# A change to a kernel

A Trainium2 kernel in Tile. Each change is traced through the code before it is run; then its result is given, and at the end why.

## The inputs

From the reference program:

~~~python
D_MODEL = 1024
BATCH = 1
SEQ = 512
DEPTH = 2
N_A = max(1, DEPTH // 2)
N_B = DEPTH - N_A
HGRN_HEADS = 8
HGRN_DK = D_MODEL // HGRN_HEADS
HGRN_DV = D_MODEL // HGRN_HEADS
HGRN_FDIM = HGRN_HEADS * HGRN_DK
HGRN_CHUNK = 16
SB_HEADS = 8
SB_HEAD_DIM = 128
SB_DIM = SB_HEADS * SB_HEAD_DIM
SB_QBLOCK = 128
PEER_HEADS = 4
PEER_NKEYS = 128
PEER_N = PEER_NKEYS * PEER_NKEYS
PEER_DK = 256
PEER_TOPK = 16
PEER_TOKEN_BLOCK = 128
NORM_EPS = 1e-6
DEPTH_2 = 1
H_A = 4
DK_A = 128
DV_A = 128
W_A = H_A * DV_A
CONV_W = 4
CHUNK = 64
H_B = 4
R_KV = 128
DV_B = 128
W_B = H_B * DV_B
H_IDX = 8
D_IDX = 64
TOPK_MAX = 256
Q_BLOCK = 128
N_BUCKETS = 32
MAX_EXACT = 16
MAX_DIST = 128
EPS = 1e-6
SPLITS = (3 * W_A, W_A, H_A, H_A, H_B * R_KV, R_KV, W_B, H_IDX * D_IDX, D_IDX, H_IDX)
SPLIT_OFFSETS = (3072 // 2, 2048, 2052, 2056, 2568, 2696, 3208, 3720, 3784)
D_IN = 3792
_drawn_inputs = setup_inputs
def setup_inputs(seed=0):
    out = dict(first_inputs(seed))
    for name, value in second_inputs(seed + 1).items():
        if name != "x":
            out[name + "_2"] = value
    return out
def setup_inputs(seed=0):
    import zlib
    import numpy as np
    out = dict(_drawn_inputs(seed))
    spreads = {}
    factors = {'norm_mix_g': 5.547,
     'norm_ffn_g': 11.333,
     'hgrn_lb_logits': 3.596,
     'hgrn_onorm_g': 7.281,
     'kv_ada_b': 5.399,
     'kv_norm_g': 7.911,
     'final_norm_g': 2.695,
     'b_ada_2': 4.402,
     'g_gdn_2': 27.914,
     'g_kv_2': 8.0,
     'rel_bias_2': 2.828,
     'g_post_2': 10.834}
    for name, (base, spread) in spreads.items():
        noise = np.random.default_rng([zlib.crc32(name.encode()), seed]).standard_normal(out[name].shape)
        drawn = base * np.exp(spread * noise) if base else spread * noise
        out[name] = __import__('jax').numpy.asarray(drawn.astype(out[name].dtype))
    for name, factor in factors.items():
        out[name] = (out[name] * factor).astype(out[name].dtype)
    return out
~~~

## The kernel

This version passes the check below. Parts that the changes do not touch are left out, as marked.

~~~python
import math
from contextlib import ExitStack
import numpy as np
import concourse.bass as bass
import concourse.tile as tile
from concourse import mybir
from concourse._compat import with_exitstack
F = mybir.dt.float32
BF = mybir.dt.bfloat16
I32 = mybir.dt.int32
U32 = mybir.dt.uint32
AF = mybir.ActivationFunctionType
OP = mybir.AluOpType
AX = mybir.AxisListType
PSUM = bass.MemoryType.PSUM
DRAM = bass.MemoryType.DRAM
D = 1024
KC = 8
NB = 4
EPS = 1e-6
NEG = -1e30
MARK = -3e38
GATHER_BUFS = 8
SPREAD = 1.05
UNITS = {(0, 0): 186, (0, 2): 224, (1, 0): 220, (1, 2): 430}
ADA_PACE = 1
W_BUFS = 4
ARENA = 56 * 256
PE_SLOTS = {(0, 0): 16, (0, 1): 16, (0, 2): 24, (0, 3): 24, (1, 0): 24, (1, 1): 24, (1, 2): 16, (1, 3): 16}
def constants():
    i = np.arange(128)
    r, c = i[:, None], i[None, :]
    f = lambda m: np.asarray(m, np.float32)
    one = np.ones((128, 128), np.float32)
    parts = [
        ("ident", f(r == c)),
        ("anti", f(r + c == 127)),
        ("ones", one),
        ("ntri", -f(r >= c)),
        ("nones", -one),
        ("before", f(r < c)),
    ]
    same = lambda n: (r // n) == (c // n)
    parts.append(("hg0", f(same(16) & (r <= c))))
    for lv, m in enumerate((16, 32, 64)):
        parts.append((f"hg{lv + 1}", f(same(2 * m) & (r % (2 * m) < m) & (c % (2 * m) >= m))))
    parts.append(("tri64", f(same(64) & (r <= c))))
    parts.append(("same64", f(same(64))))
    for lv, m in enumerate((1, 2, 4, 8, 16, 32)):
        parts.append((f"inv{lv}", f(same(2 * m) & (r % (2 * m) < m) & (c % (2 * m) >= m))))
    parts.append(("negm", np.where(c <= r, 0.0, NEG).astype(np.float32)))
    parts.append(("nafter", np.where(r >= c, NEG, 0.0).astype(np.float32)))
    parts.append(("scan", np.tile(f(np.arange(512) % 16 != 0), (128, 1))))
    parts.append(("iota", np.tile(f(np.arange(16)), (128, 1))))
    parts = dict(parts)
    at, cols = {}, 0
    order = ["ident", "ones", "iota", "hg0", "hg1", "hg2", "hg3", "scan", "ntri", "nones", "before", "nafter", "anti", "tri64",
             "same64", "inv0", "inv1", "inv2", "inv3", "inv4", "inv5", "negm"]
    for n in order:
        at[n] = (cols, parts[n].shape[1])
        cols += parts[n].shape[1]
    main = np.ascontiguousarray(np.concatenate([parts[n] for n in order], 1))
    n = np.maximum(np.arange(640) - 127, 0)
    nf = np.maximum(n, 1).astype(np.float32)
    large = 16 + (np.log(nf / np.float32(16)) / np.float32(math.log(8.0)) * np.float32(16)).astype(np.int32)
    bucket = np.where(n < 16, n, np.minimum(large, 31))
    onehot = f(np.arange(32)[:, None] == bucket[None, :])
    return main, at, np.ascontiguousarray(onehot)
def interleave(*gens):
    live = list(gens)
    while live:
        for g in list(live):
            try:
                yield next(g)
            except StopIteration:
                live.remove(g)
def run(g):
    for _ in g:
        pass
@with_exitstack
def kernel_body(ctx: ExitStack, tc: tile.TileContext, a, at, out, dump=None, stop=None):
    nc = tc.nc
    ctx.enter_context(tc.manual_schedule(engines={mybir.EngineType.SP}))
    sb = ctx.enter_context(tc.tile_pool(name="sb", bufs=1))
    ps = ctx.enter_context(tc.tile_pool(name="ps", bufs=1, space=PSUM))
    dr = ctx.enter_context(tc.tile_pool(name="dr", bufs=1, space=DRAM))
    V, A, T, G, SP = nc.vector, nc.scalar, nc.tensor, nc.gpsimd, nc.sync
    def S(name, shape, dt=F, bufs=1, tag=None):
        if dump is not None:
            n = int(np.prod(shape[1:])) * (2 if dt == BF else 4)
            o = dump.get(tag or name, (0, 0))
            dump[tag or name] = (max(o[0], n), max(o[1], bufs))
        return sb.tile(list(shape), dt, name=name, tag=tag or name, bufs=bufs)
    def t2():
        return S("t2", [128, 512], bufs=10)
    def s1(n=1):
        return S("s1", [128, n], bufs=16, tag="s1" if n == 1 else f"s{n}")
    def mmt():
        return ps.tile([128, 512], F, name="mm", bufs=2)
    def axt():
        return ps.tile([128, 512], F, name="ax", bufs=2)
    def pot():
        return ps.tile([128, 512], F, name="po", bufs=2)
    LNEXP, SIGM, GELU = "natural_log_exp_and_others", "sigmoid_and_others", "gelu_and_others"
    SETS = {AF.Exp: LNEXP, AF.Ln: LNEXP, AF.Sigmoid: SIGM, AF.Gelu: GELU}
    table = {"set": None, "load": None, "ops": []}
    after = mybir.DependencyInfo(mybir.DependencyClass.NoSync, mybir.DependencyReason.DATA)
    def act(out_, in_, fn, **kw):
        s = SETS.get(fn)
        if s and table["set"] != s:
            ld = A.preload_act_table_set(s)
            for i in table["ops"]:
                tc.add_manual_dep(ld.ins, i.ins.name, after, reason="table")
            table.update(set=s, load=ld, ops=[])
        i = A.activation(out_, in_, fn, **kw)
        if s:
            tc.add_manual_dep(i.ins, table["load"].ins.name, after, reason="table")
            table["ops"].append(i)
    def mm(o, lhsT, rhs, start=True, stop=True, **kw):
        T.matmul(o, lhsT, rhs, start=start, stop=stop, **kw)
    def tt(o, x, y, op):
        V.tensor_tensor(o, x, y, op=op)
    def ts(o, x, s, op, s2=None, op2=None):
        if op2 is None:
            V.tensor_scalar(o, x, s, None, op0=op)
        else:
            V.tensor_scalar(o, x, s, s2, op0=op, op1=op2)
    def stt(o, x, s, y, op, op2, **kw):
        V.scalar_tensor_tensor(o, x, s, y, op0=op, op1=op2, **kw)
    def four(p):
        return p.rearrange("p (a b) -> p a b", a=4)
    def each(m):
        return m.unsqueeze(1).to_broadcast([128, 4, 128])
    def b3(ap, n):
        return ap.unsqueeze(2).to_broadcast([ap.shape[0], ap.shape[1], n])
    def piece(name, i):
        o, n = at["pieces"][name][i]
        t = S("w", [128, KC, 256], bufs=W_BUFS)[:, :, :n]
        SP.dma_start(t, a[name][o:o + 128 * KC * n].rearrange("(p k n) -> p k n", p=128, k=KC))
        return t
    arena = S("arena", [128, ARENA])
    def AR(kb, *shape, dt=F):
        o, n = int(kb * 256), int(np.prod(shape))
        assert o + n <= ARENA, (kb, shape)
        v = arena[:, o:o + n]
        if dt != F:
            v = v.bitcast(dt)
        if len(shape) == 2:
            v = v.rearrange("p (a b) -> p a b", a=shape[0])
        elif len(shape) == 3:
            v = v.rearrange("p (a b c) -> p a b c", a=shape[0], b=shape[1])
        return v
    C = {}
    def load_constants(names, dst, q):
        c0 = at[names[0]][0]
        c1 = sum(at[names[-1]])
        q.dma_start(dst[:, :c1 - c0], a["cst"][:, c0:c1])
        for n in names:
            o, w = at[n]
            C[n] = dst[:, o - c0:o - c0 + w]
    eps = S("eps", [128, 1])
    one = S("one", [128, 1])
    H = [S(f"h{b}", [128, D]) for b in range(NB)]
# ... lines 164 to 166 left out
    SP.dma_start(cols, a["vec"])
    load_constants(["ident", "ones", "iota"], S("cst", [128, 272]), A)
    ident = C["ident"]
    SP.dma_start(H[0], x_rows[0:128])
    vecs = {n: cols[:, o:o + w] for n, (o, w) in at["vecs"].items()}
    def rms(src, n, scale=None):
        junk = S("junk", [128, D], BF)
        ss = s1()
        act(junk[:, :n], src, AF.Square, accum_out=ss)
        ln = s1()
        act(ln, ss, AF.Ln, scale=1.0 / n, bias=eps)
        r = s1()
        act(r, ln, AF.Exp, scale=-0.5)
        return r
    def norm_T(src, ga, sh, dst, t0):
        r = rms(src, D)
        dg = S("dg", [128, 128], bufs=4)
        ts(dg, ident, r, OP.mult)
        yield
        for half in range(2):
            p = mmt()
            for j in range(4):
                k = 4 * half + j
                mm(p[:, j * 128:(j + 1) * 128], src[:, k * 128:(k + 1) * 128], dg)
            for j in range(4):
                k = 4 * half + j
                act(dst[:, k, t0:t0 + 128], p[:, j * 128:(j + 1) * 128], AF.Identity,
                    scale=ga[:, k:k + 1], bias=sh[:, k:k + 1])
            yield
    def projT(p, w, c0, n, xT, Tn):
        for k in range(KC):
            mm(p[:n, :Tn], w[:, k, c0:c0 + n], xT[:, k, :Tn], k == 0, k == KC - 1)
    def proj(p, w, n, xT, t0):
        for k in range(KC):
            mm(p[:, :n], xT[:, k, t0:t0 + 128], w[:, k, :n], k == 0, k == KC - 1)
    def residual(w, xT, blks, gate):
        ws = [piece(w, q) for q in range(4)]
        for i, b in enumerate(blks):
            for half in range(2):
# ... lines 206 to 213 left out
                yield
    def ada(cact, name, i, bias, dst):
        acc = S("acc", [128, D], bufs=2)
        for k in range(KC):
# ... lines 218 to 228 left out
        yield
    def spread(cols, dst):
        for half in range(2):
            p = axt()
            for j in range(4):
                dg = S("dg", [128, 128], bufs=4)
                ts(dg, ident, cols[:, 4 * half + j:4 * half + j + 1], OP.mult)
                mm(p[:, j * 128:(j + 1) * 128], C["ones"], dg)
            A.copy(dst[:, half * 512:half * 512 + 512], p)
            yield
    mods = {}
    def gain(dst, g, scale):
        stt(dst, scale, 1.0, g, OP.add, OP.mult)
    states = AR(16, 8, 128)
    scm = [AR(20 + 2 * i, 4, 128) for i in range(2)]
    turn = {}
    def rot(name, kb, each, n, *shape):
        i = turn[name] = (turn.get(name, -1) + 1) % n
        return AR(kb + i * each, *shape)
    def hgrn_proj(hp, hT, got):
        w = piece("hgrn_w_in", 8 + hp)
        vn = rot("vn", 24, 2, 2, 2, 256)
# ... lines 251 to 266 left out
        sq, sg = t2(), t2()
# ... lines 268 to 277 left out
    def hgrn_pair(d, blks, og):
# ... lines 279 to 348 left out
        sq, rn = kk, lf
# ... lines 350 to 358 left out
        yield
    def hgrn(blks, hT, og):
        got = []
        yield from hgrn_proj(0, hT, got)
        for hp in range(4):
            now, nxt = got, []
            gens = [hgrn_pair(d, blks, og) for d in now]
            if hp < 3:
                gens.append(hgrn_proj(hp + 1, hT, nxt))
            yield from interleave(*gens)
            got = nxt
    def norm_blocks(blks, ga, sh, dst):
        for i, b in enumerate(blks):
            yield from norm_T(H[b], ga, sh, dst, i * 128)
    skT = {}
    def load_subkeys(l):
        skT[l] = S("skT", [128, 8, 128])
        A.dma_start(skT[l], a["peer_subkeys"][l])
    routed = {}
    def top16(src, w, best, idx):
        V.max(best[:, 0:8], src)
        V.max_index(idx[:, 0:8], best[:, 0:8], src)
        V.match_replace(w, best[:, 0:8], src, MARK)
        V.max(best[:, 8:16], w)
        V.max_index(idx[:, 8:16], best[:, 8:16], w)
    def route_q(l, blks, xTs, qTs):
        ws = [piece("peer_w_q", 4 * l + q) for q in range(4)]
# ... lines 386 to 393 left out
    def natural(xT):
        xn = S("xn", [128, D], bufs=2)
        for half in range(2):
            p = axt()
            for j in range(4):
                T.transpose(p[:, j * 128:(j + 1) * 128], xT[:, 4 * half + j], ident)
            A.copy(xn[:, half * 512:half * 512 + 512], p)
            yield
        return xn
    def route_pick(l, b, qT, xT, kb):
# ... lines 404 to 406 left out
        for half in range(2):
# ... lines 408 to 423 left out
        flat = S("rl", [128, 4, 16], U32)
# ... lines 425 to 448 left out
        idx = S("idx", [128, 64], I32, bufs=2)
        tt(idx, ex, ef[:, 1], OP.add)
        gt = S("gt", [128, 4, 16], bufs=2)
        tt(gt, best, best[:, :, 0:1].to_broadcast([128, 4, 16]), OP.subtract)
        act(gt, gt, AF.Exp)
        yield
        sm = S("rsm", [128, 4])
        V.tensor_reduce(sm, gt, axis=AX.X, op=OP.add)
        V.reciprocal(sm, sm)
        tt(gt, gt, b3(sm, 16), OP.mult)
        routed[l, b] = (idx, gt.rearrange("p a b -> p (a b)"), xn)
        yield
    u_rows = a["peer_u"].rearrange("l n d -> (l n) d")
    v_rows = a["peer_v"].rearrange("l n d -> (l n) d")
    def gather(rows, idx, e):
        t = S("g", [128, D], bufs=GATHER_BUFS)
        G.indirect_dma_start(out=t, out_offset=None, in_=rows,
                             in_offset=bass.IndirectOffsetOnAxis(ap=idx[:, e:e + 1], axis=0))
        return t
    def peer(l, b, g2):
        idx, gt, xn = routed[l, b]
        npe = PE_SLOTS[l, b]
        on_pe = [((e + 1) * npe) // 64 > (e * npe) // 64 for e in range(64)]
        hid = S("hid", [128, 64], bufs=2)
        w = S("pw", [128, 64], bufs=2)
        junk = S("junkd", [128, D], BF)
        for e in range(64):
            t = gather(u_rows, idx, e)
            stt(junk, t, 1.0, xn, OP.mult, OP.mult, accum_out=hid[:, e:e + 1])
            if e % 32 == 31:
                g = slice(e - 31, e + 1)
                act(w[:, g], hid[:, g], AF.Gelu)
                tt(w[:, g], w[:, g], gt[:, g], OP.mult)
            yield
        acc = S("acc", [128, D], bufs=2)
        vp = ps.tile([128, D], F, name="vp", bufs=1) if npe else None
        first_d, first_p, left = True, True, npe
        for e in range(64):
            t = gather(v_rows, idx, e)
            if on_pe[e]:
                dg = S("dgv", [128, 128], bufs=4)
                act(dg, ident, AF.Copy, scale=w[:, e:e + 1])
                left -= 1
                for half in range(2):
                    sl = slice(half * 512, half * 512 + 512)
                    mm(vp[:, sl], dg, t[:, sl], first_p, left == 0)
                first_p = False
            elif first_d:
                ts(acc, t, w[:, e:e + 1], OP.mult)
                first_d = False
            else:
                stt(acc, t, w[:, e:e + 1], acc, OP.mult, OP.add)
            yield
        if npe:
            tt(acc, acc, vp, OP.add)
        tt(acc, acc, g2, OP.mult)
        tt(H[b], H[b], acc, OP.add)
    kT = AR(0, 8, 512)
    vN = AR(16, NB, D)
    def keys_values(blks, hT):
        n = len(blks)
        Tn = 128 * n
        c0 = blks[0] * 128
        for q in range(4):
            w = piece("kv_w", q)
            for jj in range(2):
                p = mmt()
                projT(p, w, jj * 128, 128, hT, Tn)
                A.copy(kT[:, 2 * q + jj, c0:c0 + Tn], p[:, :Tn])
                yield
        for half in range(2):
            ws = [piece("kv_w", 4 + 2 * half + q) for q in range(2)]
            for i, b in enumerate(blks):
                p = mmt()
                for q in range(2):
                    proj(p[:, q * 256:(q + 1) * 256], ws[q], 256, hT, i * 128)
                    yield
                A.copy(vN[:, b, half * 512:half * 512 + 512], p)
                yield
    def queries(blks, hT, qT):
        Tn = 128 * len(blks)
        for q in range(4):
            w = piece("sb_w_q", q)
            for jj in range(2):
                p = mmt()
                projT(p, w, jj * 128, 128, hT, Tn)
                act(qT[:, 2 * q + jj, :Tn], p[:, :Tn], AF.Copy, scale=128 ** -0.5)
                yield
    def stick_head(b, h, q, o):
        n = b + 1
        N = 128 * n
# ... lines 540 to 563 left out
        for j in range(n):
            mm(p[:, :128], vN[:, j, h * 128:(h + 1) * 128], l[:, j * 128:(j + 1) * 128], j == 0, j == n - 1)
        A.copy(o, p[:, :128])
        yield
    def stick(blks, qT, oT):
        for i, b in enumerate(blks):
            for h in range(0, 8, 2):
                c = slice(i * 128, i * 128 + 128)
                yield from interleave(*[stick_head(b, hh, qT[:, hh, c], oT[:, hh, c]) for hh in (h, h + 1)])
    sec = {}
    halo = S("halo", [128, 12, 3])
    gst, ikT, ckn, ckT = AR(0, 4, 128), AR(2, 512), AR(4, NB, 128), AR(6, 512)
    hT2, up, cv = AR(23, KC, 128), AR(27, 12, 131), AR(33.25, 12, 128)
    iqT, qbT, gz, zbs = AR(39.5, 4, 128), AR(41.5, 4, 128), AR(43.5, 4, 128), AR(45.5, 4, 128)
    def flat(t):
        return t.rearrange("p a b -> p (a b)")
    def second_setup():
        for nm, src, n in (("dtb", a["dt_bias_2"][0], 4), ("nea", a["a_log_2"][0], 4), ("gkv", a["g_kv_2"][0], 128)):
            t = S(nm, [128, n])
            A.dma_start(t, src.unsqueeze(0).to_broadcast([128, n]))
            sec[nm] = t
        act(sec["nea"], sec["nea"], AF.Exp)
        ts(sec["nea"], sec["nea"], -1.0, OP.mult)
        load_constants(["tri64", "same64", "inv0", "inv1", "inv2", "inv3", "inv4", "inv5", "negm"], AR(18, 1152), A)
        load_constants(["anti"], AR(24, 128), A)
        sec["wuv"] = AR(16, 4, 128)
        A.dma_start(sec["wuv"], a["w_uv_2"][0].rearrange("h r d -> r h d"))
        t = sec["fg"] = S("fg", [128, D], bufs=2, tag="acc")
        A.dma_start(t, a["final_norm_g"].unsqueeze(0).to_broadcast([128, D]))
        V.memset(gst, 0.0)
        V.memset(halo, 0.0)
        yield
        rel = S("rel", [32, 4])
        A.dma_start(rel, a["rel_bias_2"])
        oh = AR(26, 640)[:32]
        A.dma_start(oh, a["onehot"])
        row = AR(30, 640)[:4]
        for c0, c1 in ((0, 512), (512, 640)):
            p = axt()
            mm(p[:4, :c1 - c0], rel, oh[:, c0:c1])
            A.copy(row[:, c0:c1], p[:4, :c1 - c0])
        yield
        scr = dr.tile([4, 640], F, name="bscr")
        A.dma_start(scr, row)
        R = AR(34, 4, 512)
        for h in range(4):
            A.dma_start(R[:, h], bass.AP(tensor=scr.tensor, offset=scr.offset + h * 640, ap=[[1, 128], [1, 512]]))
        sec["bias"] = AR(8, 4, 512)
        yield
        for h in range(4):
            p = axt()
            for c in range(4):
                mm(p[:, c * 128:(c + 1) * 128], R[:, h, 384 - 128 * c:512 - 128 * c], C["anti"])
            A.copy(sec["bias"][:, h], p)
            yield
    def second_norm(b):
        r = rms(H[b], D)
        stt(H[b], H[b], r, sec["fg"], OP.mult, OP.mult)
        yield
        yield from norm_T(H[b], mods["A2nd"], mods["sh2nd"], hT2, 0)
    def second_index(b, d):
        c = slice(b * 128, b * 128 + 128)
        w = piece("w_in_2", 14)
        p = mmt()
        proj(p, w, 144, hT2, 0)
        nat = d["nat"] = S("nat", [128, 144])
        A.copy(nat, p[:, :144])
        yield
        w = piece("w_in_2", 15)
        p = mmt()
        projT(p, w, 0, 128, hT2, 128)
        A.copy(ikT[:, c], p[:, :128])
        yield
        p = mmt()
        for q in range(2):
            w = piece("w_in_2", 12 + q)
            for jj in range(2):
                j = 2 * q + jj
                projT(p[:, j * 128:(j + 1) * 128], w, jj * 128, 128, hT2, 128)
                yield
        A.copy(flat(iqT), p)
        r = rms(nat[:, 0:128], 128)
        stt(ckn[:, b, :], nat[:, 0:128], r, sec["gkv"], OP.mult, OP.mult)
        yield
        p = axt()
        T.transpose(p[:, :128], ckn[:, b, :], ident)
        A.copy(ckT[:, c], p[:, :128])
        yield
    def second_rest(b, d):
        for j in range(0, 12, 2):
            w = piece("w_in_2", j // 2)
            p = mmt()
            for jj in range(2):
                projT(p[:, jj * 128:(jj + 1) * 128], w, jj * 128, 128, hT2, 128)
                yield
            A.copy(up[:, j:j + 2, 3:131], p[:, :256].rearrange("p (a b) -> p a b", a=2))
            if j == 0:
                V.tensor_copy(up[:, :, 0:3], halo)
            for jj in range(2):
                cw = vecs["conv"]
                ts(cv[:, j + jj], up[:, j + jj, 0:128], cw[:, j + jj:j + jj + 1], OP.mult)
                for tap in range(1, 4):
                    i = 12 * tap + j + jj
                    stt(cv[:, j + jj], up[:, j + jj, tap:tap + 128], cw[:, i:i + 1], cv[:, j + jj], OP.mult, OP.add)
                yield
        V.tensor_copy(halo, up[:, :, 128:131])
        for dst, at_ in ((qbT, 8), (gz, 6), (zbs, 10)):
            p = mmt()
            for q in range(2):
                w = piece("w_in_2", at_ + q)
                for jj in range(2):
                    j = 2 * q + jj
                    projT(p[:, j * 128:(j + 1) * 128], w, jj * 128, 128, hT2, 128)
                    yield
            if dst is qbT:
                A.copy(flat(dst), p)
                sg = t2()
                act(sg[:, :4], d["nat"][:, 128:132], AF.Sigmoid)
                d["beta"] = S("beta", [128, 4])
                V.tensor_copy(d["beta"], sg[:, :4])
                for j in range(0, 12, 4):
                    x = cv[:, j:j + 4]
                    sg = t2()
                    act(sg, flat(x), AF.Sigmoid)
                    tt(flat(x), flat(x), sg, OP.mult)
            else:
                sg = t2()
                act(sg, p, AF.Sigmoid)
                if dst is gz:
                    stt(flat(gz), p, vecs["g_gdn"], sg, OP.mult, OP.mult)
                else:
                    tt(flat(zbs), p, sg, OP.mult)
            yield
    def dsa_choose(b, d):
        N = 128 * (b + 1)
        iw = S("iw", [128, 8])
        ts(iw, d["nat"][:, 136:144], 8 ** -0.5 * 64 ** -0.5, OP.mult)
        sc = t2()
        for h in range(8):
            p = axt()
            r = slice(64 * (h % 2), 64 * (h % 2) + 64)
            mm(p[:, :N], iqT[r, h // 2, :], ikT[r, :N])
            rl = t2()
            act(rl[:, :N], p[:, :N], AF.Relu)
            if h:
                stt(sc[:, :N], rl[:, :N], iw[:, h:h + 1], sc[:, :N], OP.mult, OP.add)
            else:
                ts(sc[:, :N], rl[:, :N], iw[:, 0:1], OP.mult)
            yield
        if b == 0:
            d["mask"] = C["negm"]
            return
        tt(sc[:, N - 128:N], sc[:, N - 128:N], C["negm"], OP.add)
        for i in range(16):
            m8 = s1(8)
            V.max(m8, sc[:, :N])
            V.match_replace(sc[:, :N], m8, sc[:, :N], MARK)
            yield
        ts(sc[:, :N], sc[:, :N], MARK, OP.not_equal, NEG, OP.mult)
        d["mask"] = sc[:, :N]
        yield
    def dsa_attend(b, d):
        N = 128 * (b + 1)
        for h in range(4):
            p = pot()
            mm(p[:, :N], qbT[:, h], ckT[:, :N])
            l = t2()
            m, s = s1(), s1()
            stt(l[:, :N], p[:, :N], 128 ** -0.5, sec["bias"][:, h, 512 - N:], OP.mult, OP.add)
            yield
            V.tensor_tensor_reduce(out=l[:, :N], in0=l[:, :N], in1=d["mask"], op0=OP.add, op1=OP.max, scale=1.0,
                                   scalar=MARK, accum_out=m)
            ts(m, m, -1.0, OP.mult)
            yield
            act(l[:, :N], l[:, :N], AF.Exp, bias=m, accum_out=s)
            yield
            V.reciprocal(s, s)
            dg = S("dg", [128, 128], bufs=4)
            ts(dg, ident, s, OP.mult)
            yield
            p = pot()
            for j in range(b + 1):
                mm(p[:, j * 128:(j + 1) * 128], l[:, j * 128:(j + 1) * 128], dg)
            pT = t2()
            A.copy(pT[:, :N], p[:, :N])
            yield
            p = axt()
            for j in range(b + 1):
                mm(p[:, :128], ckn[:, j], pT[:, j * 128:(j + 1) * 128], j == 0, j == b)
            o = S("kn", [128, 128], bufs=2)
            A.copy(o, p[:, :128])
            yield
            mm(p[:, 128:256], sec["wuv"][:, h], o)
            tt(hT2[:, 4 + h], p[:, 128:256], zbs[:, h], OP.mult)
            yield
    def gdn(b, d):
        LT, aT, kg, dT = (AR(47.5 + 2 * i, 4, 128) for i in range(4))
        kbg, vb, wT = (AR(27 + 2 * i, 4, 128) for i in range(3))
        q, k, v = cv[:, 0:4], cv[:, 4:8], cv[:, 8:12]
        bt = d["beta"]
        for x in (q, k):
            sq = t2()
            act(sq, flat(x), AF.Square)
            p = axt()
            mm(p, C["ones"], sq)
            yield
            act(sq, p, AF.Ln, bias=eps)
            act(sq, sq, AF.Exp, scale=-0.5)
            yield
            if x is q:
                stt(flat(x), flat(x), 128 ** -0.5, sq, OP.mult, OP.mult)
            else:
                tt(flat(x), flat(x), sq, OP.mult)
        g4 = S("g4", [128, 24])
        x4, l4, g, col = g4[:, 0:4], g4[:, 4:8], g4[:, 8:12], g4[:, 12:20]
        tt(x4, d["nat"][:, 132:136], sec["dtb"], OP.add)
        act(l4, x4, AF.Abs)
        act(l4, l4, AF.Exp, scale=-1.0)
        act(l4, l4, AF.Ln, bias=one)
        stt(g, x4, 0.0, l4, OP.max, OP.add)
        tt(g, g, sec["nea"], OP.mult)
        yield
# ... lines 786 to 801 left out
        eg = t2()
        act(eg, gcr, AF.Exp)
        for h in range(4):
            ts(dT[:, h], four(gcr)[:, h], gc[:, h:h + 1], OP.subtract, 0.0, OP.min)
        yield
        act(flat(dT), flat(dT), AF.Exp)
        p = pot()
        for h in range(4):
            mm(four(p)[:, h], k[:, h], q[:, h])
        yield
        tt(dT, dT, each(C["tri64"]), OP.mult)
        tt(flat(aT), p, flat(dT), OP.mult)
        tt(flat(q), flat(q), eg, OP.mult)
        db = t2()
        tt(four(db), each(ident), b3(bt, 128), OP.mult)
        yield
        pb, p = pot(), pot()
        mm(pb, C["ones"], db)
        for h in range(4):
            mm(four(p)[:, h], k[:, h], k[:, h])
        yield
        tt(flat(dT), pb, flat(dT), OP.mult)
        tt(flat(LT), p, flat(dT), OP.mult)
        yield
        p = axt()
# ... lines 827 to 837 left out
        for lv in range(6):
# ... lines 839 to 851 left out
            Y = four(t2())
# ... lines 853 to 867 left out
        act(flat(wT), p, AF.Copy, scale=-1.0)
# ... lines 869 to 871 left out
        for c in range(2):
# ... lines 873 to 882 left out
            if b < NB - 1 or c == 0:
# ... lines 884 to 887 left out
                for h in range(4):
                    stt(gst[:, h], gst[:, h], four(eg)[:, h, 64 * c + 63:64 * c + 64], four(p)[:, h], OP.mult, OP.add)
            yield
        sq = t2()
        act(sq, po, AF.Square)
        p = axt()
        mm(p, C["ones"], sq)
        yield
        act(sq, p, AF.Ln, scale=1.0 / 128, bias=eps)
        act(sq, sq, AF.Exp, scale=-0.5)
        yield
        tt(sq, po, sq, OP.mult)
        tt(flat(hT2[:, 0:4]), sq, flat(gz), OP.mult)
        yield
    def second_out(b):
        pp, ss = [], s1(2)
        for half in range(2):
            p = mmt()
            for q in range(2):
                w = piece("w_out_2", 2 * half + q)
                proj(p[:, q * 256:(q + 1) * 256], w, 256, hT2, 0)
                yield
            junk = S("junk", [128, D], BF)
            act(junk[:, :512], p, AF.Square, accum_out=ss[:, half:half + 1])
            pp.append(p)
        r = s1()
        tt(r, ss[:, 0:1], ss[:, 1:2], OP.add)
        act(r, r, AF.Ln, scale=1.0 / D, bias=eps)
        act(r, r, AF.Exp, scale=-0.5)
        yield
        for half in range(2):
            sl = slice(half * 512, half * 512 + 512)
            tmp = t2()
            stt(tmp, pp[half], r, mods["gcolrow"][:, sl], OP.mult, OP.mult)
            tt(H[b][:, sl], H[b][:, sl], tmp, OP.add)
            A.dma_start(out_rows[b * 128:(b + 1) * 128, sl], H[b][:, sl])
            yield
    def second(b):
        d = {}
        yield from second_norm(b)
        yield from second_index(b, d)
        yield from interleave(dsa_choose(b, d), second_rest(b, d))
        yield from interleave(gdn(b, d), dsa_attend(b, d))
        yield from second_out(b)
    V.memset(eps, EPS)
    V.memset(one, 1.0)
    for t in scm:
        V.memset(t, 0.0)
    for b in range(1, NB):
        A.dma_start(H[b], x_rows[b * 128:(b + 1) * 128])
    load_constants(["hg0", "hg1", "hg2", "hg3", "scan"], AR(40, 1024), A)
    load_subkeys(0)
    cacts = {}
# ... lines 941 to 969 left out
    def ada_other(w, i, cact, bias, name):
        cols = S("m" + name, [128, 8])
        yield from ada(cact, w, i, bias[:, 8 * i:8 * i + 8], cols)
        mods[name] = cols
    def ada_rest():
# ... lines 975 to 983 left out
        mods["ada"] = True
    def row(tag, name):
        t = S(tag, [128, D], bufs=1)
        yield from spread(mods[name], t)
        mods[name + "row"] = t
    def hgrn_stage(blks):
        hT, og = AR(0, KC, 256), AR(8, KC, 256)
        yield from norm_blocks(blks, mods["A10"], mods["sh10"], hT)
        yield from hgrn(blks, hT, og)
    def hgrn_end(blks):
        yield from residual("hgrn_w_out", AR(8, KC, 256), blks, mods["g10row"])
    def queries_of(l, blks, kx, kq):
        xTs = {b: AR(kx + 4 * i, KC, 128) for i, b in enumerate(blks)}
        qTs = {b: AR(kq + 4 * i, KC, 128) for i, b in enumerate(blks)}
        yield from route_q(l, blks, xTs, qTs)
    def pick(l, b, kq, kx, kb):
        i = b % 2
        yield from route_pick(l, b, AR(kq + 4 * i, KC, 128), AR(kx + 4 * i, KC, 128), kb)
    def stick_stage(blks):
        hT, qT = AR(32, KC, 256), AR(40, KC, 256)
        yield from norm_blocks(blks, mods["Akv"], mods["shkv"], hT)
        yield from keys_values(blks, hT)
        yield from norm_blocks(blks, mods["A11"], mods["sh11"], hT)
        yield from queries(blks, hT, qT)
        yield from stick(blks, qT, qT)
        yield from residual("sb_w_out", qT, blks, mods["g11row"])
    def stick_setup():
        load_constants(["ntri", "nones", "before", "nafter"], AR(48, 512), A)
        yield
    def subkeys(l):
        load_subkeys(l)
        yield
    def chain(*makes):
        for m in makes:
            yield from m()
    def merge(main, side, total):
        n = 256
        count = done = 0
        for _ in main:
            done += 1
            want = min(done * SPREAD / n, 1.0) * total
            while side and count < want:
                if next(side, side) is side:
                    side = None
                else:
                    count += 1
        for _ in side or ():
            count += 1
        return count
    def dumpH():
        for b in range(NB):
            SP.dma_start(out_rows[b * 128:(b + 1) * 128], H[b])
    def prologue(rest):
        def until(name):
            while name not in mods:
                next(rest)
        yield from hgrn_stage([0, 1])
# ... lines 1041 to 1052 left out
    for _ in prologue(rest):
        steps += 1
        for _ in range(int(steps * ADA_PACE) - int((steps - 1) * ADA_PACE)):
            next(rest, None)
    if stop == "h0":
        for _ in rest:
            pass
        return dumpH()
    run(rest)
    units = {"prologue": steps}
    beside = {
        (0, 0): [lambda: hgrn_stage([2, 3]), lambda: hgrn_end([2, 3]), lambda: queries_of(0, [2, 3], 0, 8),
                 lambda: pick(0, 2, 8, 0, 44), lambda: pick(0, 3, 8, 0, 44)],
        (0, 2): [stick_setup, lambda: row("g1row", "g11"), lambda: stick_stage([0, 1]), lambda: subkeys(1),
                 lambda: queries_of(1, [0, 1], 32, 40), lambda: pick(1, 0, 40, 32, 50), lambda: pick(1, 1, 40, 32, 50)],
        (1, 0): [lambda: stick_stage([2, 3]), lambda: queries_of(1, [2, 3], 32, 40),
                 lambda: pick(1, 2, 40, 32, 50), lambda: pick(1, 3, 40, 32, 50)],
        (1, 2): [second_setup, lambda: row("g1row", "gcol"), lambda: second(0), lambda: second(1), lambda: second(2)],
    }
    for l in range(2):
        for b in (0, 2):
            if b == 0 and l == 1:
                run(row("g2row", "g21"))
            g2 = mods[f"g2{l}row"]
            main = chain(lambda: peer(l, b, g2), lambda: peer(l, b + 1, g2))
            units[l, b] = merge(main, chain(*beside[l, b]), UNITS[l, b])
            if stop == f"p{l}{b}":
                return dumpH()
    run(second(3))
    if dump is not None:
        dump["units"] = units
PIECES = {n: [(c, c + 256) for c in range(0, w, 256)] for n, w in (
    ("hgrn_w_in", 4096), ("hgrn_w_out", D), ("kv_w", 2 * D), ("sb_w_q", D), ("sb_w_out", D), ("peer_w_q", D),
    ("w_out_2", D))}
PIECES["w_in_2"] = [(c, c + 256) for c in (0, 256, 512, 768, 1024, 1280, 1536, 1792, 2056, 2312, 2696, 2952, 3208, 3464)]
PIECES["w_in_2"] += [(2568, 2696, 2048, 2056, 3784, 3792), (3720, 3784, 3720, 3784)]
def lay(inputs):
    v = {n: np.asarray(x) for n, x in inputs.items()}
    at = {"pieces": {}, "vecs": {}}
    for n, cuts in PIECES.items():
        parts, o = [], 0
# ... lines 1094 to 1118 left out
def build(nc, inputs, **kw):
    v, at = lay(inputs)
    arrays = {}
    args = {}
    for name, x in v.items():
        x = arrays[f"in_{name}_dram"] = np.ascontiguousarray(x)
        args[name] = nc.dram_tensor(f"in_{name}_dram", x.shape, mybir.dt.from_np(x.dtype), kind="ExternalInput").ap()
    out = nc.dram_tensor("out_0_dram", (1, 512, D), F, kind="ExternalOutput").ap()
    with tile.TileContext(nc, schedule_with_timeline_sim=True) as tc:
        kernel_body(tc, args, at, out, **kw)
    return arrays
def kernel(**inputs):
    import concourse.bacc as bacc
    from concourse.bass_utils import run_bass_kernel_spmd
    nc = bacc.Bacc("TRN2", target_bir_lowering=False, num_devices=1)
    arrays = build(nc, inputs)
    r = run_bass_kernel_spmd(nc, [arrays], core_ids=[0])
    return r.results[0]["out_0_dram"]
~~~

## The check

Each version is built for the chip and then run in the instruction-level simulator with its race detector on. The run must end, and the outputs must be finite and agree with the reference within bounds. A version can fail by a data race, a semaphore race, a deadlock, NaN or inf, wrong values, a read of memory that it has not written, or a refusal by the build. The simulator fills memory that was never written with NaN and refuses most reads of bytes that still belong to an earlier tile. Tile gives a tile its slot at its first write; tiles of one tag take their slots in the order in which the code first writes them, while other ready work may be reordered; a deadlock over slots is found when the kernel is built.

## Change 1, to the kernel above

~~~diff
--- before.py
+++ after.py
@@ -22,10 +22,11 @@
 MARK = -3e38
 GATHER_BUFS = 8
 SPREAD = 1.05
-UNITS = {(0, 0): 186, (0, 2): 224, (1, 0): 220, (1, 2): 430}
-ADA_PACE = 1
+UNITS = {(0, 0): 186, (0, 2): 224, (1, 0): 220, (1, 2): 382}
+PACE = {(0, 0): 1.05, (0, 2): 1.05, (1, 0): 1.05, (1, 2): 1.2}
+ADA_PACE = 1.0
 W_BUFS = 4
-ARENA = 56 * 256
+ARENA = 15488
 PE_SLOTS = {(0, 0): 16, (0, 1): 16, (0, 2): 24, (0, 3): 24, (1, 0): 24, (1, 1): 24, (1, 2): 16, (1, 3): 16}
 def constants():
     i = np.arange(128)
@@ -170,7 +171,7 @@
     SP.dma_start(H[0], x_rows[0:128])
     vecs = {n: cols[:, o:o + w] for n, (o, w) in at["vecs"].items()}
     def rms(src, n, scale=None):
-        junk = S("junk", [128, D], BF)
+        junk = t2().bitcast(BF)
         ss = s1()
         act(junk[:, :n], src, AF.Square, accum_out=ss)
         ln = s1()
@@ -458,6 +459,11 @@
         tt(gt, gt, b3(sm, 16), OP.mult)
         routed[l, b] = (idx, gt.rearrange("p a b -> p (a b)"), xn)
         yield
+    WAIT = object()
+    finished = set()
+    def after_peer(l, b):
+        while (l, b) not in finished:
+            yield WAIT
     u_rows = a["peer_u"].rearrange("l n d -> (l n) d")
     v_rows = a["peer_v"].rearrange("l n d -> (l n) d")
     def gather(rows, idx, e):
@@ -486,7 +492,7 @@
         for e in range(64):
             t = gather(v_rows, idx, e)
             if on_pe[e]:
-                dg = S("dgv", [128, 128], bufs=4)
+                dg = S("dgv", [128, 128], bufs=3)
                 act(dg, ident, AF.Copy, scale=w[:, e:e + 1])
                 left -= 1
                 for half in range(2):
@@ -503,6 +509,7 @@
             tt(acc, acc, vp, OP.add)
         tt(acc, acc, g2, OP.mult)
         tt(H[b], H[b], acc, OP.add)
+        finished.add((l, b))
     kT = AR(0, 8, 512)
     vN = AR(16, NB, D)
     def keys_values(blks, hT):
@@ -573,8 +580,9 @@
     sec = {}
     halo = S("halo", [128, 12, 3])
     gst, ikT, ckn, ckT = AR(0, 4, 128), AR(2, 512), AR(4, NB, 128), AR(6, 512)
-    hT2, up, cv = AR(23, KC, 128), AR(27, 12, 131), AR(33.25, 12, 128)
-    iqT, qbT, gz, zbs = AR(39.5, 4, 128), AR(41.5, 4, 128), AR(43.5, 4, 128), AR(45.5, 4, 128)
+    def chain(*makes):
+        for m in makes:
+            yield from m()
     def flat(t):
         return t.rearrange("p a b -> p (a b)")
     def second_setup():
@@ -585,7 +593,7 @@
         act(sec["nea"], sec["nea"], AF.Exp)
         ts(sec["nea"], sec["nea"], -1.0, OP.mult)
         load_constants(["tri64", "same64", "inv0", "inv1", "inv2", "inv3", "inv4", "inv5", "negm"], AR(18, 1152), A)
-        load_constants(["anti"], AR(24, 128), A)
+        load_constants(["anti"], AR(23, 128), A)
         sec["wuv"] = AR(16, 4, 128)
         A.dma_start(sec["wuv"], a["w_uv_2"][0].rearrange("h r d -> r h d"))
         t = sec["fg"] = S("fg", [128, D], bufs=2, tag="acc")
@@ -616,87 +624,88 @@
                 mm(p[:, c * 128:(c + 1) * 128], R[:, h, 384 - 128 * c:512 - 128 * c], C["anti"])
             A.copy(sec["bias"][:, h], p)
             yield
-    def second_norm(b):
+    def second_norm(b, t0, hT):
         r = rms(H[b], D)
         stt(H[b], H[b], r, sec["fg"], OP.mult, OP.mult)
         yield
-        yield from norm_T(H[b], mods["A2nd"], mods["sh2nd"], hT2, 0)
-    def second_index(b, d):
-        c = slice(b * 128, b * 128 + 128)
-        w = piece("w_in_2", 14)
-        p = mmt()
-        proj(p, w, 144, hT2, 0)
-        nat = d["nat"] = S("nat", [128, 144])
-        A.copy(nat, p[:, :144])
-        yield
-        w = piece("w_in_2", 15)
-        p = mmt()
-        projT(p, w, 0, 128, hT2, 128)
-        A.copy(ikT[:, c], p[:, :128])
-        yield
-        p = mmt()
-        for q in range(2):
-            w = piece("w_in_2", 12 + q)
-            for jj in range(2):
-                j = 2 * q + jj
-                projT(p[:, j * 128:(j + 1) * 128], w, jj * 128, 128, hT2, 128)
-                yield
-        A.copy(flat(iqT), p)
-        r = rms(nat[:, 0:128], 128)
-        stt(ckn[:, b, :], nat[:, 0:128], r, sec["gkv"], OP.mult, OP.mult)
-        yield
-        p = axt()
-        T.transpose(p[:, :128], ckn[:, b, :], ident)
-        A.copy(ckT[:, c], p[:, :128])
-        yield
-    def second_rest(b, d):
+        yield from norm_T(H[b], mods["A2nd"], mods["sh2nd"], hT, t0)
+    def by_heads(hT, Tn, first):
+        m = min(512 // Tn, 4)
+        p = None
+        for j in range(4):
+            if j % 2 == 0:
+                w = piece("w_in_2", first + j // 2)
+            if j % m == 0:
+                p = mmt()
+            projT(p[:, j % m * Tn:(j % m + 1) * Tn], w, j % 2 * 128, 128, hT, Tn)
+            yield (slice(j + 1 - m, j + 1), p[:, :m * Tn]) if (j + 1) % m == 0 else None
+    def second_conv(Tn, hT, cv):
         for j in range(0, 12, 2):
             w = piece("w_in_2", j // 2)
             p = mmt()
             for jj in range(2):
-                projT(p[:, jj * 128:(jj + 1) * 128], w, jj * 128, 128, hT2, 128)
-                yield
-            A.copy(up[:, j:j + 2, 3:131], p[:, :256].rearrange("p (a b) -> p a b", a=2))
-            if j == 0:
-                V.tensor_copy(up[:, :, 0:3], halo)
+                projT(p[:, jj * Tn:(jj + 1) * Tn], w, jj * 128, 128, hT, Tn)
+                yield
+            up = rot("up", 50.375, 2.0625, 2, 2, 3 + Tn)
+            A.copy(up[:, :, 0:3], halo[:, j:j + 2])
+            A.copy(up[:, :, 3:3 + Tn], p[:, :2 * Tn].rearrange("p (a b) -> p a b", a=2))
+            A.copy(halo[:, j:j + 2], up[:, :, Tn:Tn + 3])
             for jj in range(2):
                 cw = vecs["conv"]
-                ts(cv[:, j + jj], up[:, j + jj, 0:128], cw[:, j + jj:j + jj + 1], OP.mult)
+                ts(cv[:, j + jj], up[:, jj, 0:Tn], cw[:, j + jj:j + jj + 1], OP.mult)
                 for tap in range(1, 4):
                     i = 12 * tap + j + jj
-                    stt(cv[:, j + jj], up[:, j + jj, tap:tap + 128], cw[:, i:i + 1], cv[:, j + jj], OP.mult, OP.add)
-                yield
-        V.tensor_copy(halo, up[:, :, 128:131])
-        for dst, at_ in ((qbT, 8), (gz, 6), (zbs, 10)):
-            p = mmt()
-            for q in range(2):
-                w = piece("w_in_2", at_ + q)
-                for jj in range(2):
-                    j = 2 * q + jj
-                    projT(p[:, j * 128:(j + 1) * 128], w, jj * 128, 128, hT2, 128)
-                    yield
-            if dst is qbT:
-                A.copy(flat(dst), p)
-                sg = t2()
-                act(sg[:, :4], d["nat"][:, 128:132], AF.Sigmoid)
-                d["beta"] = S("beta", [128, 4])
-                V.tensor_copy(d["beta"], sg[:, :4])
-                for j in range(0, 12, 4):
-                    x = cv[:, j:j + 4]
+                    stt(cv[:, j + jj], up[:, jj, tap:tap + Tn], cw[:, i:i + 1], cv[:, j + jj], OP.mult, OP.add)
+                yield
+    def second_silu(Tn, cv, ds):
+        for d in ds:
+            d["beta"] = S("beta", [128, 4], bufs=2)
+            act(d["beta"], d["nat"][:, 128:132], AF.Sigmoid)
+        for j in range(0, 12, 512 // Tn):
+            x = flat(cv[:, j:j + 512 // Tn])
+            sg = t2()
+            act(sg, x, AF.Sigmoid)
+            tt(x, x, sg, OP.mult)
+        yield
+    def second_small(b, t0, hT, d):
+        p = mmt()
+        proj(p, d["w"], 144, hT, t0)
+        nat = d["nat"] = S("nat", [128, 144], bufs=2)
+        A.copy(nat, p[:, :144])
+        yield
+    def second_shared(b, d):
+        nat = d["nat"]
+        r = rms(nat[:, 0:128], 128)
+        stt(ckn[:, b, :], nat[:, 0:128], r, sec["gkv"], OP.mult, OP.mult)
+        yield
+        p = axt()
+        T.transpose(p[:, :128], ckn[:, b, :], ident)
+        A.copy(ckT[:, b * 128:b * 128 + 128], p[:, :128])
+        yield
+    def second_index(c0, Tn, hT, iqT):
+        w = piece("w_in_2", 15)
+        p = mmt()
+        projT(p, w, 0, 128, hT, Tn)
+        A.copy(ikT[:, c0:c0 + Tn], p[:, :Tn])
+        yield
+        for r in by_heads(hT, Tn, 12):
+            if r:
+                A.copy(flat(iqT[:, r[0]]), r[1])
+            yield
+    def second_gates(Tn, hT, gz, zbs):
+        for dst, at_ in ((gz, 6), (zbs, 10)):
+            for r in by_heads(hT, Tn, at_):
+                if r:
                     sg = t2()
-                    act(sg, flat(x), AF.Sigmoid)
-                    tt(flat(x), flat(x), sg, OP.mult)
-            else:
-                sg = t2()
-                act(sg, p, AF.Sigmoid)
-                if dst is gz:
-                    stt(flat(gz), p, vecs["g_gdn"], sg, OP.mult, OP.mult)
-                else:
-                    tt(flat(zbs), p, sg, OP.mult)
-            yield
-    def dsa_choose(b, d):
+                    act(sg[:, :r[1].shape[1]], r[1], AF.Sigmoid)
+                    if dst is gz:
+                        stt(flat(gz[:, r[0]]), r[1], vecs["g_gdn"], sg[:, :r[1].shape[1]], OP.mult, OP.mult)
+                    else:
+                        tt(flat(zbs[:, r[0]]), r[1], sg[:, :r[1].shape[1]], OP.mult)
+                yield
+    def dsa_choose(b, d, iqT):
         N = 128 * (b + 1)
-        iw = S("iw", [128, 8])
+        iw = S("iw", [128, 8], bufs=2)
         ts(iw, d["nat"][:, 136:144], 8 ** -0.5 * 64 ** -0.5, OP.mult)
         sc = t2()
         for h in range(8):
@@ -722,7 +731,7 @@
         ts(sc[:, :N], sc[:, :N], MARK, OP.not_equal, NEG, OP.mult)
         d["mask"] = sc[:, :N]
         yield
-    def dsa_attend(b, d):
+    def dsa_attend(b, d, qbT, zbs, mix):
         N = 128 * (b + 1)
         for h in range(4):
             p = pot()
@@ -754,16 +763,18 @@
             A.copy(o, p[:, :128])
             yield
             mm(p[:, 128:256], sec["wuv"][:, h], o)
-            tt(hT2[:, 4 + h], p[:, 128:256], zbs[:, h], OP.mult)
-            yield
-    def gdn(b, d):
-        LT, aT, kg, dT = (AR(47.5 + 2 * i, 4, 128) for i in range(4))
-        kbg, vb, wT = (AR(27 + 2 * i, 4, 128) for i in range(3))
+            tt(mix[:, 4 + h], p[:, 128:256], zbs[:, h], OP.mult)
+            yield
+    def gdn(b, d, cv, gz, mix):
+        LT, aT, dT = (AR(54.5 + 2 * i, 4, 128) for i in range(3))
+        more = S("skT", [128, 8, 128])
+        kg, vb = more[:, 0:4], more[:, 4:8]
+        kbg, wT = dT, LT
         q, k, v = cv[:, 0:4], cv[:, 4:8], cv[:, 8:12]
         bt = d["beta"]
         for x in (q, k):
             sq = t2()
-            act(sq, flat(x), AF.Square)
+            act(four(sq), x, AF.Square)
             p = axt()
             mm(p, C["ones"], sq)
             yield
@@ -771,10 +782,10 @@
             act(sq, sq, AF.Exp, scale=-0.5)
             yield
             if x is q:
-                stt(flat(x), flat(x), 128 ** -0.5, sq, OP.mult, OP.mult)
+                stt(x, x, 128 ** -0.5, four(sq), OP.mult, OP.mult)
             else:
-                tt(flat(x), flat(x), sq, OP.mult)
-        g4 = S("g4", [128, 24])
+                tt(x, x, four(sq), OP.mult)
+        g4 = S("g4", [128, 24], bufs=2)
         x4, l4, g, col = g4[:, 0:4], g4[:, 4:8], g4[:, 8:12], g4[:, 12:20]
         tt(x4, d["nat"][:, 132:136], sec["dtb"], OP.add)
         act(l4, x4, AF.Abs)
@@ -811,7 +822,7 @@
         yield
         tt(dT, dT, each(C["tri64"]), OP.mult)
         tt(flat(aT), p, flat(dT), OP.mult)
-        tt(flat(q), flat(q), eg, OP.mult)
+        tt(q, q, four(eg), OP.mult)
         db = t2()
         tt(four(db), each(ident), b3(bt, 128), OP.mult)
         yield
@@ -897,17 +908,18 @@
         act(sq, sq, AF.Exp, scale=-0.5)
         yield
         tt(sq, po, sq, OP.mult)
-        tt(flat(hT2[:, 0:4]), sq, flat(gz), OP.mult)
-        yield
-    def second_out(b):
+        while not d.get("gates"):
+            yield
+        tt(mix[:, 0:4], four(sq), gz, OP.mult)
+        yield
+    def second_out(b, t0, mix, ws):
         pp, ss = [], s1(2)
         for half in range(2):
             p = mmt()
             for q in range(2):
-                w = piece("w_out_2", 2 * half + q)
-                proj(p[:, q * 256:(q + 1) * 256], w, 256, hT2, 0)
-                yield
-            junk = S("junk", [128, D], BF)
+                proj(p[:, q * 256:(q + 1) * 256], ws[2 * half + q], 256, mix, t0)
+                yield
+            junk = t2().bitcast(BF)
             act(junk[:, :512], p, AF.Square, accum_out=ss[:, half:half + 1])
             pp.append(p)
         r = s1()
@@ -922,13 +934,58 @@
             tt(H[b][:, sl], H[b][:, sl], tmp, OP.add)
             A.dma_start(out_rows[b * 128:(b + 1) * 128, sl], H[b][:, sl])
             yield
-    def second(b):
-        d = {}
-        yield from second_norm(b)
-        yield from second_index(b, d)
-        yield from interleave(dsa_choose(b, d), second_rest(b, d))
-        yield from interleave(gdn(b, d), dsa_attend(b, d))
-        yield from second_out(b)
+    def second(blks):
+        n = len(blks)
+        Tn = 128 * n
+        hT, mix = AR(22.5, KC, Tn), AR(22.5 if n == 2 else 26.5, KC, Tn)
+        cv, qbT, gz, zbs = AR(30.5, 12, Tn), AR(42.5, 4, Tn), AR(46.5, 4, Tn), AR(50.5, 4, Tn)
+        iqT = AR(54.5 if n == 2 else 36.5, 4, Tn)
+        ds = [{} for _ in blks]
+        t0s = [128 * i for i in range(n)]
+        each_ = list(zip(blks, t0s, ds))
+        def of(t, t0):
+            return t[:, :, t0:t0 + 128]
+        def small():
+            for b, t0, d in each_:
+                yield from second_norm(b, t0, hT)
+            w = piece("w_in_2", 14)
+            for b, t0, d in each_:
+                d["w"] = w
+                yield from second_small(b, t0, hT, d)
+        def index():
+            yield from second_index(blks[0] * 128, Tn, hT, iqT)
+            for b, t0, d in each_:
+                yield from second_shared(b, d)
+        def conv():
+            yield from second_conv(Tn, hT, cv)
+            yield from second_silu(Tn, cv, ds)
+        def others():
+            for r in by_heads(hT, Tn, 8):
+                if r:
+                    A.copy(flat(qbT[:, r[0]]), r[1])
+                yield
+            yield from second_gates(Tn, hT, gz, zbs)
+            for d in ds:
+                d["gates"] = True
+        def delta():
+            for b, t0, d in each_:
+                yield from gdn(b, d, of(cv, t0), of(gz, t0), of(mix, t0))
+        def attend():
+            for b, t0, d in each_:
+                yield from dsa_attend(b, d, of(qbT, t0), of(zbs, t0), of(mix, t0))
+        def choose():
+            yield from interleave(*[dsa_choose(b, d, of(iqT, t0)) for b, t0, d in each_])
+        yield from small()
+        if n == 2:
+            yield from index()
+            yield from interleave(choose(), chain(conv, others))
+            yield from interleave(delta(), attend())
+        else:
+            yield from conv()
+            yield from interleave(delta(), chain(index, lambda: interleave(choose(), others()), attend))
+        ws = [piece("w_out_2", q) for q in range(4)]
+        for b, t0, _ in each_:
+            yield from second_out(b, t0, mix, ws)
     V.memset(eps, EPS)
     V.memset(one, 1.0)
     for t in scm:
@@ -1013,18 +1070,18 @@
     def subkeys(l):
         load_subkeys(l)
         yield
-    def chain(*makes):
-        for m in makes:
-            yield from m()
-    def merge(main, side, total):
+    def merge(main, side, total, pace):
         n = 256
         count = done = 0
         for _ in main:
             done += 1
-            want = min(done * SPREAD / n, 1.0) * total
+            want = min(done * pace / n, 1.0) * total
             while side and count < want:
-                if next(side, side) is side:
+                step = next(side, side)
+                if step is side:
                     side = None
+                elif step is WAIT:
+                    break
                 else:
                     count += 1
         for _ in side or ():
@@ -1067,7 +1124,7 @@
                  lambda: queries_of(1, [0, 1], 32, 40), lambda: pick(1, 0, 40, 32, 50), lambda: pick(1, 1, 40, 32, 50)],
         (1, 0): [lambda: stick_stage([2, 3]), lambda: queries_of(1, [2, 3], 32, 40),
                  lambda: pick(1, 2, 40, 32, 50), lambda: pick(1, 3, 40, 32, 50)],
-        (1, 2): [second_setup, lambda: row("g1row", "gcol"), lambda: second(0), lambda: second(1), lambda: second(2)],
+        (1, 2): [second_setup, lambda: row("g1row", "gcol"), lambda: second([0, 1]), lambda: after_peer(1, 2), lambda: second([2])],
     }
     for l in range(2):
         for b in (0, 2):
@@ -1075,10 +1132,10 @@
                 run(row("g2row", "g21"))
             g2 = mods[f"g2{l}row"]
             main = chain(lambda: peer(l, b, g2), lambda: peer(l, b + 1, g2))
-            units[l, b] = merge(main, chain(*beside[l, b]), UNITS[l, b])
+            units[l, b] = merge(main, chain(*beside[l, b]), UNITS[l, b], PACE[l, b])
             if stop == f"p{l}{b}":
                 return dumpH()
-    run(second(3))
+    run(second([3]))
     if dump is not None:
         dump["units"] = units
 PIECES = {n: [(c, c + 256) for c in range(0, w, 256)] for n, w in (
~~~

### Trace

1. Hunks in order. Constants: `ARENA` 14336 to 15488 floats, per-stage `PACE`. `rms`: the `junk` tile becomes `t2().bitcast(BF)`. `WAIT`, `finished`, `after_peer` are new. `dgv` goes from 4 to 3 buffers. `chain` moves up; the fixed views `hT2, up, cv, iqT, ...` go. `anti` moves from 24 to 23. The projection part is split into `by_heads`, `second_conv`, `second_silu`, `second_small`, `second_shared`, `second_index`, `second_gates`, most of them taking `Tn` 128 or 256. `nat`, `beta`, `g4`, `iw` get 2 buffers. `gdn` puts `kg, vb` in tag `skT` and aliases `kbg, wT = dT, LT`. `second_out` takes four held pieces. `second(blks)` handles [0,1], [2], [3]. `merge` knows `WAIT`.

2. Arena bounds, in floats. For n=2: `hT` and `mix` 5760..7808; `cv` 7808..10880; `qbT` 10880..11904; `gz` 11904..12928; `zbs` 12928..13952; `iqT` 13952..14976. `LT` 13952..14464, `aT` ..14976, `dT` ..15488. The last equals `ARENA`, so the assert holds. `up`: 50.375*256 = 12896, 518 floats, to 13414; the second at 52.4375*256 = 13424, to 13942, below 13952.

3. `up` overlaps the last 32 floats of `gz` and nearly all of `zbs`. Is either live? `chain(conv, others)` writes them only after the last conv trip, and for n=1 `yield from conv()` precedes everything. All are views of one tile, so ordering is by tracked access. Closed.

4. n=2: `mix` is `hT`. The readers of `hT` are small, index, conv and others, all issued before `interleave(delta(), attend())`. `LT/aT` cover `iqT`, whose readers in `choose()` have also been issued. For n=1, `hT` is 5760..6784, `mix` 6784..7808, `cv` 7808..9344, `iqT` 9344..9856: disjoint, as is needed since delta runs beside index and others.

5. Setup views: constants 4608..5760, `anti` 5888..6016, `oh` 6656..7296, `row` 7680..8320, `R` 8704..10752, bias 2048..4096. `hT` destroys `anti`, but its only printed reader is the bias loop, before any `second`. `negm` ends at 5760, exactly where `hT` begins.

6. `by_heads`, Tn=256: m=2. j=0 loads a piece and a bank, columns 0..256; j=1 fills 256..512 and yields slice(0,2) with 512 columns; j=3 yields slice(2,4). Tn=128: m=4, one bank, a yield at j=3 of slice(0,4). Each accumulation group finishes before the next one starts in that bank, so clearing the bits loses no partial sum (the Trainium skill, PSUM page). `flat(iqT[:, r[0]])` is contiguous because whole heads are taken.

7. `second_conv`, j=0: `up[:, :, 0:3]` comes from `halo[:, 0:2]`, zeroed in setup; the projected data fills 3..3+Tn; then halo takes `Tn:Tn+3`, the last three tokens. The taps read tap..tap+Tn, at most Tn+3. At j=10 the pair 10,11 is handled alike. The two rotating views are reused only at j+4, with tracked hazards. The 256-token state passes correctly to block 2.

8. `second_silu`: Tn=256 steps by 2, 512 elements; Tn=128 steps by 4. `beta` is [128,4] from `nat` columns written by `second_small` for that same d. Two blocks need two `nat`, two `beta` and two `iw`; each has bufs=2. One `g4` is live at a time.

9. `gdn` with strided views: `four(sq)`, `x` and `four(eg)` are all [128,4,128]; `k[:, h]` is 128 contiguous. Mix is written as [128,4,128]. Lines inside gdn are left out, so whether they flatten `v` or `k` cannot be seen.

10. Do the aliases `kbg = dT`, `wT = LT` clash? dT's last printed read is `tt(flat(LT), p, flat(dT))`. `wT` is written after the level loop. The writes of `kbg` and the loop's reads of LT are left out; the printed order permits both aliases. `skT` has one buffer; its last subkey reader is `pick(1, 3, ...)` in stage (1,0), before second starts, and successive gdn calls do not overlap.

11. The gate wait: `while not d.get("gates")` comes after `tt(sq, po, sq)`, so no PSUM bank is held there. In n=2 the gates are already set. In n=1 `interleave` keeps advancing others, which sets them and depends on nothing in delta. It ends.

12. Slots. `attend` takes each pot and reads it before a yield; it holds one axt across a yield and needs no further one to release it. `choose` frees its axt in the same step. For n=1, `by_heads` holds one mmt and finishes without another. New is that attend now also runs beside gdn's later phases. `po` occupies one pot there; attend's pots need only the other in turn. t2: mask, l, pT on attend's side (three, as before), while sc, rl, sg, junk beside n=1 gdn are short. Gdn's own t2 and PSUM use is partly left out, so this stays a residual risk.

13. `w`: piece 14 is held over both blocks while `second_norm` takes no piece. The four `w_out_2` pieces fill exactly four slots, loaded after everything else has issued its reads, and no peer code takes `w`. SP order is code order, so it agrees.

14. `second_out` holds two mmt until its last stt; the next block's first mmt comes later in code. `fg` keeps one `acc` slot; peers 2 and 3 use the other in sequence, with the add to H before the next acc.

15. `after_peer(1, 2)`: second([2]) must see H[2] finished. `finished.add((1, 2))` runs after `tt(H[b], ...)` is emitted. Until then merge gets `WAIT` and breaks, so main advances. When main ends, both keys are present and the drain loop finishes. With pace 1.2, done=213 already gives want 382; any remainder drains after. Blocks 0 and 1 were finished in stage (1,0).

16. `rms`: t2 is 512 floats, bitcast to 1024 bf16, enough for n=1024. It is a written scratch that nobody reads. ScalarE into SBUF may write bf16. `bitcast` is already used on arena views.

17. Space: arena +4608 bytes, junk -2048, `dgv` -512, `nat` +576, the rest about +150: near +2.8 KB before padding. Large printed tags (arena 61952, H 16384, w 32768, t2 20480, g 32768, acc and xn 16384, skT 4096, rows 8192, junkd 2048, dg/dgv/cst/kn about 5700) give some 200 KB decimal against about 208 KiB usable; small printed ones add about 5 KB. The total cannot be formed with tiles left out. The remainder is several KB.

18. Weighing: no printed line gives a wrong index, an unwritten read or an unordered access. The riskiest new access is second([2]) reading H[2], closed by `after_peer(1, 2)`; next is `mix` over `hT`, closed by the order of the two interleaves. Remaining risks rank as space, then a slot deadlock in the new overlap of attend with gdn's tail. The forecast is a pass.

Verdict before the run: it passes the check (chance of passing: 77 in 100).

### Result

The version passed the check.

## Why change 1 passed

A near version deadlocked:

~~~text
DeadlockException: Deadlock detected!
Tile iw_10430 (needed by I-10431, InstTensorScalarPtr from kernel.py::126) is waiting for a slot of tag 'iw' (without tag= or offset=, a tile's tag is its name) of pool 'sb' (bufs=1); all of that tag's slots are held by iw_10406.
Tile g4_11714 (needed by I-11715, InstTensorTensor from kernel.py::123) is waiting for a slot of tag 'g4' (without tag= or offset=, a tile's tag is its name) of pool 'sb' (bufs=1); all of that tag's slots are held by g4_11124.
[cut]
~~~

From that version to this one (the hunks that bear on the fault; 8 others are left out):

~~~diff
--- before.py
+++ after.py
@@ -700,5 +706,5 @@
     def dsa_choose(b, d, iqT):
         N = 128 * (b + 1)
-        iw = S("iw", [128, 8])
+        iw = S("iw", [128, 8], bufs=2)
         ts(iw, d["nat"][:, 136:144], 8 ** -0.5 * 64 ** -0.5, OP.mult)
         sc = t2()
@@ -780,5 +786,5 @@
             else:
                 tt(x, x, four(sq), OP.mult)
-        g4 = S("g4", [128, 24])
+        g4 = S("g4", [128, 24], bufs=2)
         x4, l4, g, col = g4[:, 0:4], g4[:, 4:8], g4[:, 8:12], g4[:, 12:20]
         tt(x4, d["nat"][:, 132:136], sec["dtb"], OP.add)
~~~

The easiest place to break is `choose()` for two blocks. It interleaves `dsa_choose` for blocks 0 and 1, so block 1's `iw` is written while block 0 still needs its own through `iw[:, h:h + 1]` at h=7. The line that keeps this right is `iw = S("iw", [128, 8], bufs=2)`.

With one slot, the message says `iw_10430` waits while `iw_10406` holds it. Likely cycle: block 1's `sc` is first written by the `ts` that reads the new `iw`. Tile keeps first writes of tag `t2` in code order, so block 0's next `rl` must come after that `sc`. Block 0's remaining reads of the old `iw` need that `rl`, and the old slot is released only after them.

The `g4` line names the single slot of two successive `gdn` calls. It is likely work stuck behind the first wait; the cut message does not show whether `g4` needed its second slot.

Two other places in the change are protected and not shown by the run. `while not d.get("gates")` keeps the `gz` read after its write in code order when `delta()` runs beside `others()`. `after_peer(1, 2)` keeps the read of `H[2]` after the peer's add.

On a chip. No chip run of this version is shown, and a pass in the simulator leaves that open.

The trace in hindsight. The forecast was right. Step 8 decided the shown fault: two interleaved blocks need two `iw`, and bufs=2 gives them; it did not trace the cycle through `t2`. Steps 11 and 15 close the gate and `H[2]` orders.

Unsettled, step 12: "New is that attend now also runs beside gdn's later phases". The former code already had `interleave(gdn(b, d), dsa_attend(b, d))`; how far its attend reached into gdn depends on yields in the left-out lines. The step does not name index, choose and others as new beside gdn for one block.

False, step 12: it counts `sc` among the short t2 tiles. For b above 0, `d["mask"] = sc[:, :N]` makes it the mask, so it lives from the first head of choose until attend's last read; it is the same tile that the step counts as mask.

False, step 15: "done=213 already gives want 382". 213 * 1.2 / 256 * 382 is about 381.4; 382 comes at done=214, though count does reach 382 at 213.

Steps 9, 10 and 12 rested partly on left-out gdn lines, and step 17 on an unformed total. The pass settles slots, space and those aliases for the checker.

To carry over. When generators that each keep a tile across yields become interleaved, count the live tiles per tag, and follow the first-write order of shared tags such as `t2` for a cycle. Where a producer moves beside its consumer, find the line that delays the consumer's emission.
